# A change to a kernel

A Trainium2 kernel in Tile for eight cores. Each change is traced through the code before it is run; then its result is given, and at the end why.

## The inputs

From the reference program:

~~~python
D_MODEL = 2048
BATCH = 1
SEQ = 256
DEPTH = 2
N_A_LAYERS = DEPTH // 2
N_B_LAYERS = DEPTH - N_A_LAYERS
CONV_WIDTH = 31
CONV_DIM = D_MODEL
HEAD_DIM = 128
N_HEADS = D_MODEL // HEAD_DIM
ATTN_DIM = N_HEADS * HEAD_DIM
DILATED_GROUPS = ((128, 1), (512, 4), (2048, 16))
N_GROUPS = len(DILATED_GROUPS)
BLOCK = 128
N_BUCKETS = 32
MAX_EXACT = N_BUCKETS // 2
MAX_DISTANCE = 2048
EPS = 1e-6
kernel_name = "yoco_conformer_dilated_hybrid"
_drawn_inputs = setup_float32
def setup_float32(seed: int = 0) -> dict:
    key = jax.random.key(0)
    ks = jax.random.split(key, 16)
    f32 = jnp.float32
    D, E = D_MODEL, CONV_DIM
    nrm = lambda k, shape, scale: jax.random.normal(k, shape, f32) * scale
    return {
        "x": nrm(ks[0], (BATCH, SEQ, D), 1.0),
        "a_norm": 1.0 + nrm(ks[1], (N_A_LAYERS, D), 0.02),
        "a_w_in": nrm(ks[2], (N_A_LAYERS, D, 3 * E), D ** -0.5),
        "a_conv_w": nrm(ks[3], (N_A_LAYERS, CONV_WIDTH, E), CONV_WIDTH ** -0.5),
        "a_conv_b": nrm(ks[4], (N_A_LAYERS, E), 0.02),
        "a_ln_g": 1.0 + nrm(ks[5], (N_A_LAYERS, E), 0.02),
        "a_ln_b": nrm(ks[6], (N_A_LAYERS, E), 0.02),
        "a_w_out": nrm(ks[7], (N_A_LAYERS, E, D), E ** -0.5),
        "kv_norm": 1.0 + nrm(ks[8], (D,), 0.02),
        "w_kv": nrm(ks[9], (D, 2 * N_GROUPS * ATTN_DIM), D ** -0.5),
        "b_norm": 1.0 + nrm(ks[10], (N_B_LAYERS, D), 0.02),
        "b_w_in": nrm(ks[11], (N_B_LAYERS, D, (N_GROUPS + 1) * ATTN_DIM), D ** -0.5),
        "b_w_out": nrm(ks[12], (N_B_LAYERS, ATTN_DIM, D), ATTN_DIM ** -0.5),
        "rel_bias": nrm(ks[13], (N_BUCKETS, N_HEADS), 0.2),
        "final_norm": 1.0 + nrm(ks[14], (D,), 0.02),
    }
def setup_float32(seed=0):
    import zlib
    import numpy as np
    out = dict(_drawn_inputs(seed))
    spreads = {}
    factors = {'a_norm': 5.271,
     'a_conv_b': 3.67,
     'a_ln_g': 6.616,
     'a_ln_b': 7.917,
     'kv_norm': 8.0,
     'b_norm': 8.0,
     'rel_bias': 3.376,
     'final_norm': 2.785}
    for name, (base, spread) in spreads.items():
        noise = np.random.default_rng([zlib.crc32(name.encode()), seed]).standard_normal(out[name].shape)
        drawn = base * np.exp(spread * noise) if base else spread * noise
        out[name] = __import__('jax').numpy.asarray(drawn.astype(out[name].dtype))
    for name, factor in factors.items():
        out[name] = (out[name] * factor).astype(out[name].dtype)
    return out
def setup_inputs():
    return {k: jnp.asarray(v).astype(jnp.bfloat16) for k, v in setup_float32(0).items()}
~~~

## The kernel

This version passes the check below. Parts that the changes do not touch are left out, as marked.

~~~python
import math
import ml_dtypes
import numpy as np
from concourse import bass, mybir
BF = mybir.dt.bfloat16
HF = mybir.dt.float16
F32 = mybir.dt.float32
ACT = mybir.ActivationFunctionType
ALU = mybir.AluOpType
AX = mybir.AxisListType
ENG = mybir.EngineType
D = 2048
S = 256
KT = 16
TAPS = 31
PAD = TAPS - 1
EPS = 1e-6
HD = 128
NG = 3
NEG = -1.0e30
GROUP = [list(range(8))]
ALL = ("core_a", "core_b", "hbm")
def input_shard_spec():
    return {
        "a_conv_w": (None, None, ALL),
        "a_conv_b": (None, ALL),
# ... lines 27 to 35 left out
def _bucket(d):
    if d < 16:
        return d
    v = np.float32(math.log(d / 16.0) / math.log(2048 / 16) * 16)
    return min(16 + int(v), 31)
def _tables():
    onehot = np.zeros((32, 384), np.float32)
    mask = np.zeros((2, NG, 384), np.float32)
    for x in range(384):
        d = 255 - x
        if d >= 0:
            onehot[_bucket(d), x] = 1.0
        for g, (win, dil) in enumerate(((128, 1), (512, 4), (2048, 16))):
            ok = d >= 0 and d % dil == 0 and d // dil <= win // dil
            mask[:, g, x] = 0.0 if ok else NEG
    return onehot, mask
def kernel(tc, ins, outs):
    nc = tc.nc
# ... lines 54 to 57 left out
    with (
        tc.tile_pool(name="cst", bufs=1) as cst,
        tc.tile_pool(name="wts", bufs=8) as wts,
        tc.tile_pool(name="act", bufs=1) as sb,
        tc.tile_pool(name="tmp", bufs=2) as tmp,
        tc.tile_pool(name="drm", bufs=1, space=bass.MemoryType.DRAM) as drm,
        tc.tile_pool(name="ps", bufs=3, space=bass.MemoryType.PSUM) as ps,
        tc.tile_pool(name="psb", bufs=2, space=bass.MemoryType.PSUM) as psb,
        tc.tile_pool(name="pso", bufs=1, space=bass.MemoryType.PSUM) as pso,
    ):
        st_all = sb.tile([8, 2, 2, 256], BF, name="st_all")
        y_all = sb.tile([128, 2, 8, 2, 128], HF, name="y_all")
        ss_all = sb.tile([8, 2, 2, 128], BF, name="ss_all")
        xk_all = sb.tile([128, 2, 8, 2, 128], HF, name="xk_all")
        xb_all = sb.tile([128, 2, 8, 2, 128], HF, name="xb_all")
        o_all = y_all
        f_all = xk_all[:].rearrange("p h r c f -> p h r (c f)").bitcast(BF)
        fs_all = sb.tile([128, 2, 8, 1], F32, name="fs_all")
        with (
            tc.manual_schedule(engines={ENG.PE, ENG.Activation, ENG.DVE}),
            tc.collective(
                replica_groups=GROUP,
                shared_outs=[st_all[:], y_all[:], ss_all[:], xk_all[:], xb_all[:], fs_all[:]],
                sems=24,
            ) as cc,
        ):
            sems = list(cc.sems)
            def bcast(out_ap, in_ap, pattern):
                sem = sems.pop(0)
                inc = cc.remote_dma_broadcast_einops(out_ap, in_ap, remote_sem=sem, repeat=pattern)
                trig = cc.last_trigger
                cc.wait_inc(sem, inc, acquire=[out_ap])
                return trig
            def after(inst, dep):
                tc.add_manual_dep(
                    inst.ins,
                    dep.ins.name,
                    mybir.DependencyInfo(mybir.DependencyClass.Sync, mybir.DependencyReason.DATA),
                    reason="dma pacing",
                )
            g = nc.gpsimd
            rows = cst.tile([16, 128], BF, name="rows")
            rows_c = cst.tile([64, 128], BF, name="rows_c")
            pid = nc.sync.partition_id()
            x_d = ins["x"].rearrange("o (t p) d -> p (o t) d", p=128)
            xin = [tmp.tile([128, D], BF, tag="xs", bufs=3, name="xin%d" % h) for h in range(2)]
# ... lines 104 to 106 left out
            rows_p = cst.tile([16, 128], BF, name="rows_p")
            nc.vector.memset(rows_p[:], 0.0)
            def wload(name, view, parts=2, dep=None):
                t = wts.tile([128, KT, 256], BF, tag="w", name=name)
                v = view.rearrange("(k p) e -> p k e", p=128)
                n = KT // parts
                for i in range(parts):
                    di = nc.sync.dma_start(out=t[:, i * n:(i + 1) * n, :], in_=v[:, i * n:(i + 1) * n, :])
                    if dep is not None:
                        after(di, dep)
                return t
            def colsl(w, part):
                return w[:, bass.ds(pid * 256 + part * D, 256)]
            class Halves:
                def __init__(self, name, view):
                    self.t = wts.tile([128, KT, 256], BF, tag="w", name=name)
                    self.v = view.rearrange("(k p) e -> p k e", p=128)
                def __getitem__(self, i):
                    return self.t[i]
                def load(self, i, dep=None, parts=2):
                    n = KT // parts
                    di = nc.sync.dma_start(out=self.t[:, i * n:(i + 1) * n, :], in_=self.v[:, i * n:(i + 1) * n, :])
                    if dep is not None:
                        after(di, dep)
            a_w = ins["a_w_in"][0]
            w_b = Halves("w_b", colsl(a_w, 1))
            w_b.load(0, parts=4)
            nc.sync.dma_start(out=rows[0:16, :], in_=ins["a_norm"][0, :].rearrange("(k p) -> k p", p=128))
            nc.scalar.dma_start(out=rows_c[0:62, :], in_=ins["a_conv_w"][0].rearrange("i (c p) -> (i c) p", p=128))
            for i in range(1, 4):
                w_b.load(i, parts=4)
            w_a = wload("w_a", colsl(a_w, 0), 4)
            for i, nm in enumerate(("a_conv_b", "a_ln_g", "a_ln_b", "kv_norm", "b_norm")):
                v = ins[nm][0, :] if nm != "kv_norm" else ins[nm][:]
                nc.sync.dma_start(out=rows_p[2 * i:2 + 2 * i, :], in_=v.rearrange("(k p) -> k p", p=128))
# ... lines 142 to 144 left out
            idb = cst.tile([128, 128], BF, name="idb")
# ... lines 146 to 149 left out
            idf = cst.tile([128, 128], F32, name="idf")
            g.tensor_copy(idf[:], idb[:])
            xr = sb.tile([128, 2, 256], BF, name="xr")
            nc.sync.dma_start(out=xr[:], in_=ins["x"][:, :, bass.ds(pid * 256, 256)].rearrange("o (t p) d -> p (o t) d", p=128))
            oh = cst.tile([32, 384], BF, name="oh")
            nc.sync.dma_start(out=oh[:], in_=oh_d[:, :])
            rb = cst.tile([32, 2], BF, name="rb")
            nc.sync.dma_start(out=rb[:], in_=ins["rel_bias"][:, :])
            mk = cst.tile([2 * NG, 384], F32, name="mk")
            nc.sync.dma_start(out=mk[:], in_=mask_d.rearrange("a b f -> (a b) f"))
            gf = cst.tile([128, 256], BF, name="gf")
            nc.sync.dma_start(out=gf[:], in_=ins["final_norm"][:].partition_broadcast(128))
            jrev = cst.tile([128, 128], BF, name="jrev")
            nc.sync.dma_start(out=jrev[:], in_=jrev_d[:, :])
            w_oa = wts.tile([128, KT, 256], BF, tag="w", name="w_oa")
            oa_v = ins["a_w_out"][0].rearrange("(k p) e -> p k e", p=128)
            nc.sync.dma_start(out=w_oa[:, 0:8, :], in_=oa_v[:, 0:8, :])
            w_kv = ins["w_kv"]
            w_v = [Halves("w_v%d" % i, colsl(w_kv, 2 * i + 1)) for i in range(NG)]
            w_v[0].load(0)
            idh = cst.tile([128, 128], HF, name="idh")
            g.tensor_copy(idh[:], idf[:])
            wz_t = cst.tile([128, 512], BF, name="wz_t")
            nc.vector.memset(wz_t[:], 0.0)
            epsb = cst.tile([128, 1], F32, name="epsb")
            nc.vector.memset(epsb[:], EPS)
            mean_c = cst.tile([128, 1], BF, name="mean_c")
            nc.vector.memset(mean_c[:], 1.0 / D)
            mean_h = cst.tile([128, 1], HF, name="mean_h")
            nc.vector.memset(mean_h[:], 1.0 / D)
            ones8 = cst.tile([8, 128], BF, name="ones8")
            nc.vector.memset(ones8[:], 1.0)
            onesb = cst.tile([128, 128], BF, name="onesb")
            nc.vector.memset(onesb[:], 1.0)
            sc_bc = sb.tile([128, 2, 256], F32, name="sc_bc")
            rbA = sb.tile([128, 2, 128], F32, name="rbA")
            sci_tok = sb.tile([128, 2], F32, name="sci_tok")
            pw = pso.tile([128, 512], F32, tag="po", name="pw")
            def warm(n, m):
                for i in range(n):
                    nc.tensor.matmul(pw[:, 0:m], wz_t[:, 0:128], wz_t[:, 0:m], start=True, stop=True)
            warm(8, 512)
            def rstd_from(out, ms, tmp_tile):
                nc.scalar.activation(tmp_tile, ms, ACT.Ln, bias=epsb[:], scale=1.0)
                nc.scalar.activation(out, tmp_tile, ACT.Exp, scale=-0.5)
            def sg1(e, in_, **kw):
                nc.scalar.activation(e, in_, ACT.Exp, scale=-1.0, **kw)
            def sg2(e):
                nc.vector.tensor_scalar(e, e, 1e18, 1.0, ALU.min, ALU.add)
            def sg3(e):
                nc.scalar.activation(e, e, ACT.Ln)
                nc.scalar.activation(e, e, ACT.Exp, scale=-1.0)
            def sigmoid(e, in_):
                sg1(e, in_)
                sg2(e)
                sg3(e)
            prm_a = cst.tile([128, 96], F32, name="prm_a")
            prm = cst.tile([128, 16], F32, name="prm")
            hT = sb.tile([128, 2, KT, 128], HF, tag="hT", name="hT")
            rss = []
            xss = []
            def x_sq(h, ssa, q, on_act, cs=None):
                cs = cs or slice(q * 512, (q + 1) * 512)
                sq = tmp.tile([128, 512], BF, tag="sqj%d" % on_act, name="sq")[:, 0:cs.stop - cs.start]
                if on_act:
                    nc.scalar.activation(sq, xin[h][:, cs], ACT.Square, scale=D ** -0.5, accum_out=ssa[:, q:q + 1])
                else:
                    nc.vector.scalar_tensor_tensor(
                        sq, xin[h][:, cs], 1.0 / D, xin[h][:, cs], ALU.mult, ALU.mult, accum_out=ssa[:, q:q + 1]
                    )
            def x_rs(h, ssa):
                ss = tmp.tile([128, 1], F32, tag="ss", name="ss")
                nc.vector.reduce_sum(ss[:], ssa[:], axis=AX.X)
                rs = tmp.tile([128, 1], F32, tag="rs", name="rs")
                rstd_from(rs[:], ss[:], ss[:])
                rss.append(rs)
                return rs
            def x_diag(rs):
                dd = tmp.tile([128, 2, 128], BF, tag="dd", name="dd")
                nc.vector.tensor_scalar(dd[:, 0, :], idf[:], rs[:], None, ALU.mult)
                nc.vector.scalar_tensor_tensor(dd[:, 1, :], idf[:], rs[:], dd[:, 0, :], ALU.mult, ALU.subtract)
                return dd
            def x_scale(h):
                rs = rss[h]
                sc = tmp.tile([128, 2], F32, tag="sc", name="sc")
                nc.vector.tensor_scalar(sc[:, 0:1], rs[:], 1.0, None, ALU.min)
                nc.vector.reciprocal(sc[:, 1:2], sc[:, 0:1])
                nc.vector.tensor_copy(sci_tok[:, h:h + 1], sc[:, 1:2])
            def x_xs(h, qs, on_act=()):
                xs, rs = xss[h], rss[h]
                for q in qs:
                    cs = slice(q * 512, (q + 1) * 512)
                    if q in on_act:
                        nc.scalar.mul(xs[:, cs], xin[h][:, cs], rs[:])
                    else:
                        nc.vector.tensor_scalar(xs[:, cs], xin[h][:, cs], rs[:], None, ALU.mult)
            def x_tr(h, qs, on_act=(), big=()):
                for q in qs:
                    if q in big:
                        pt = psb.tile([128, 4, 4, 128], HF, tag="big", name="pt")[:, 0]
                    else:
                        pt = ps.tile([128, 4, 128], HF, tag="pj", name="pt")
# ... lines 252 to 265 left out
            dg = cst.tile([128, 2, TAPS, 128], BF, name="dg")
            pa = ps.tile([128, 512], BF, tag="pj", name="pa")
# ... lines 268 to 270 left out
            ssa0 = tmp.tile([128, 5], F32, tag="ssa0", bufs=1, name="ssa0")
# ... lines 272 to 279 left out
            xss.append(tmp.tile([128, D], HF, tag="xs", bufs=3, name="xs0"))
            x_xs(0, (0, 2, 1, 3), (2, 3))
            ssa1 = tmp.tile([128, 4], F32, tag="ssa", name="ssa")
# ... lines 283 to 294 left out
            u = sb.tile([128, 2, PAD + S], HF, name="u")
            nc.vector.memset(u[:, :, 0:PAD], 0.0)
            def newA():
                return ps.tile([128, 2, 128], F32, tag="pj", name="pA")
            def projA(p, w, h, ks=range(KT)):
                ks = list(ks)
                for k in ks:
                    for ct in range(2):
                        nc.tensor.matmul(
                            p[:, ct, :],
                            w[:, k, ct * 128:(ct + 1) * 128],
                            hT[:, h, k, :],
                            start=(k == 0 and ct == 0),
                            stop=(k == KT - 1 and ct == 1),
                        )
            def newE():
                return tmp.tile([128, 2, 128], F32, tag="eb", bufs=3, name="e")
            def u_mul(h, p, sg):
                for ct in range(2):
                    nc.vector.tensor_tensor(
                        u[:, ct, PAD + h * 128:PAD + (h + 1) * 128], p[:, ct, :], sg[:, ct, :], ALU.mult
                    )
            c_sb = sb.tile([128, 2, 2, 128], HF, name="c_sb")
            csq = sb.tile([128, 2, 2, 128], BF, name="csq")
# ... lines 319 to 326 left out
            def params():
                pr = ps.tile([128, 512], BF, tag="pj", name="pr")
                nc.tensor.transpose(pr[:, 0:16], rows_p[:], idb[0:16, 0:16])
                nc.vector.tensor_copy(prm[:], pr[:, 0:16])
                nc.vector.tensor_scalar(prm[:, 10:12], prm[:, 4:6], -1.0, None, ALU.mult)
            def conv(h, cts=(0, 1)):
                for ct in cts:
                    p = ps.tile([128, 512], F32, tag="pj", name="pc")
# ... lines 335 to 344 left out
            def stats(h):
                p = psb.tile([128, 1024], F32, tag="big", name="pst")
                for ct in range(2):
                    nc.tensor.matmul(p[0:1, 0:128], mean_h[:], c_sb[:, h, ct, :], start=(ct == 0), stop=(ct == 1))
                for ct in range(2):
                    nc.tensor.matmul(p[0:1, 128:256], mean_c[:], csq[:, h, ct, :], start=(ct == 0), stop=(ct == 1))
                return p
            def hl(p, n, mark):
                st = tmp.tile([1, 2, n], BF, tag="st%d" % n, name="st")
                marks[mark] = nc.scalar.copy(st[:, 0, :], p[0:1, 0:n])
                nc.vector.tensor_tensor(st[:, 1, :], p[0:1, 0:n], st[:, 0, :], ALU.subtract)
                return st
            def stats_send(h, p):
                st = hl(p, 256, "e1%d" % h)
                trig["e1%d" % h] = bcast(
                    st_all[:, h].rearrange("p a f -> p (a f)"), st[:].rearrange("p a f -> p (a f)"), "R p f -> S (R p) f"
                )
            def ln_mm(h):
                p = pso.tile([128, 2, 128], F32, tag="po", name="pl")
                for i in range(2):
                    nc.tensor.matmul(
                        p[:].rearrange("p a b -> p (a b)"), ones8[:], st_all[:, h, i, :], start=(i == 0), stop=(i == 1)
                    )
                return p
            def ln_rs(h, p, mid=None):
                d = tmp.tile([128, 2, 128], F32, tag="d", name="d")
                va = tmp.tile([128, 128], F32, tag="va", name="va")
                nc.scalar.activation(va[:], p[:, 0, :], ACT.Square)
                nc.vector.tensor_tensor(va[:], p[:, 1, :], va[:], ALU.subtract)
                nc.vector.tensor_scalar(va[:], va[:], 0.0, None, ALU.max)
                if mid is not None:
                    mid()
                rstd_from(va[:], va[:], va[:])
                nc.vector.tensor_tensor(
                    d[:], c_sb[:, h, :, :], p[:, 0:1, :].to_broadcast([128, 2, 128]), ALU.subtract
                )
                return d, va
            def ln_x(h, d, va, e, mid=None):
                for ct in range(2):
                    nc.vector.scalar_tensor_tensor(d[:, ct, :], d[:, ct, :], lg(ct), va[:], ALU.mult, ALU.mult)
                    sg1(e[:, ct, :], d[:, ct, :], bias=nlb(ct))
                    if ct == 0 and mid is not None:
                        mid()
            def ez_den(e):
                nc.vector.tensor_scalar(e, e, 4.0e9, 1.0, ALU.min, ALU.add)
            def ln_y(h, d, e, ez, pz, mid=None):
                q = tmp.tile([128, 2, 128], F32, tag="q", name="q")
                y = tmp.tile([128, 2, 128], HF, tag="y", name="y")
                for ct in range(2):
                    ez_den(e[:, ct, :])
                    nc.vector.tensor_tensor(e[:, ct, :], e[:, ct, :], ez[:, ct, :], ALU.mult)
                    sg3(e[:, ct, :])
                for ct in range(2):
                    nc.vector.scalar_tensor_tensor(q[:, ct, :], d[:, ct, :], lb(ct), pz[:, ct, :], ALU.add, ALU.mult)
                if mid is not None:
                    mid()
                for ct in range(2):
                    yi = nc.vector.tensor_tensor(y[:, ct, :], q[:, ct, :], e[:, ct, :], ALU.mult)
                    marks.setdefault("e2%d" % h, yi)
                    trig["e2%d" % h] = bcast(y_all[:, h, :, ct, :], y[:, ct, :], "R p f -> S p R f")
            x1T = sb.tile([128, 2, S], F32, name="x1T")
            xres = sb.tile([128, 2, S], F32, name="xres")
            bsrc = sb.tile([128, 2, 2, 128], HF, name="bsrc")
            def prep_s(h, dd):
                p = psb.tile([128, 1024], F32, tag="big", name="psc")
                for i in range(2):
                    nc.tensor.matmul(p[:, 0:128], onesb[:], dd[:, i, :], start=(i == 0), stop=(i == 1))
                nc.scalar.copy(rbA[:, h, :], p[:, 0:128])
            def prep_c(h):
                x_scale(h)
                nc.vector.tensor_scalar(sc_bc[:, h, 0:128], rbA[:, h, :], 1.0, None, ALU.min)
                nc.vector.reciprocal(sc_bc[:, h, 128:256], sc_bc[:, h, 0:128])
            def prep_x():
                pt = psb.tile([128, 2, 2, 128], BF, tag="big", name="px")
                for h in range(2):
                    for ct in range(2):
                        nc.tensor.transpose(pt[:, ct, h, :], xr[:, h, ct * 128:(ct + 1) * 128], idb[:])
                nc.vector.tensor_copy(xres[:].rearrange("p c (h f) -> p c h f", h=2), pt[:])
            KORD = list(range(0, KT, 2)) + list(range(1, KT, 2))
            def outA(h, ct):
                p = ps.tile([128, 512], F32, tag="pj", name="pO")
                for k in KORD:
                    nc.tensor.matmul(
                        p[:, 0:128],
                        w_oa[:, k, ct * 128:(ct + 1) * 128],
                        y_all[:, h, k // 2, k % 2, :],
                        start=(k == KORD[0]),
                        stop=(k == KORD[-1]),
                    )
                return p
            def outA_ev(h, ct, p, sq):
                hs = slice(h * 128, (h + 1) * 128)
                ksrc = tmp.tile([128, 128], HF, tag="ksrc", name="ksrc")
                nc.vector.tensor_tensor(x1T[:, ct, hs], p[:, 0:128], xres[:, ct, hs], ALU.add)
                nc.vector.scalar_tensor_tensor(
                    ksrc[:], x1T[:, ct, hs], gk(ct), sc_bc[:, h, 0:128], ALU.mult, ALU.mult
                )
                trig["e3%d" % h] = bcast(xk_all[:, h, :, ct, :], ksrc[:], "R p f -> S p R f")
                nc.scalar.activation(sq[:, ct, :], x1T[:, ct, hs], ACT.Square)
                nc.vector.scalar_tensor_tensor(
                    bsrc[:, h, ct, :], x1T[:, ct, hs], gb(ct), sc_bc[:, h, 0:128], ALU.mult, ALU.mult
                )
            def e3b(h):
                trig["e3b%d" % h] = bcast(xb_all[:, h], bsrc[:, h], "R p c f -> S p R c f")
            def ssx(h, sq):
                p = psb.tile([128, 1024], F32, tag="big", name="pss")
                for ct in range(2):
                    nc.tensor.matmul(p[0:1, 0:128], mean_c[:], sq[:, ct, :], start=(ct == 0), stop=(ct == 1))
                st = hl(p, 128, "e3s%d" % h)
                trig["e3s%d" % h] = bcast(
                    ss_all[:, h].rearrange("p a f -> p (a f)"), st[:].rearrange("p a f -> p (a f)"), "R p f -> S (R p) f"
                )
            rbc = sb.tile([128, S], F32, name="rbc")
            rtok = sb.tile([128, 2], F32, name="rtok")
            def rstdB(h):
                p = pso.tile([128, 512], F32, tag="po", name="pr")
                for i in range(2):
                    nc.tensor.matmul(p[:, 0:128], ones8[:], ss_all[:, h, i, :], start=(i == 0), stop=False)
                for i in range(2):
                    nc.tensor.matmul(p[:, 128:129], ss_all[:, h, i, :], ones8[:, 0:1], start=False, stop=(i == 1))
                l1 = tmp.tile([128, 129], F32, tag="l1", name="l1")
                rstd_from(l1[:], p[:, 0:129], l1[:])
                nc.vector.tensor_tensor(rtok[:, h:h + 1], l1[:, 128:129], sci_tok[:, h:h + 1], ALU.mult)
                nc.vector.tensor_tensor(rbc[:, h * 128:(h + 1) * 128], l1[:, 0:128], sc_bc[:, h, 128:256], ALU.mult)
            v_sb = sb.tile([128, 2, NG, 256], BF, name="v_sb")
            def mmV(gi, h):
                p = ps.tile([128, 512], F32, tag="pj", name="pV")
                for k in KORD:
                    nc.tensor.matmul(
                        p[:, 0:256], xk_all[:, h, k // 2, k % 2, :], w_v[gi][:, k, :], start=(k == KORD[0]), stop=(k == KORD[-1])
                    )
                return p
            def evV(gi, h, p):
                nc.scalar.mul(v_sb[:, h, gi, :], p[:, 0:256], rtok[:, h:h + 1])
            def projT(w, src, hd):
                p = ps.tile([128, 512], F32, tag="pj", name="pT")
                for k in KORD:
                    nc.tensor.matmul(
                        p[:, 0:256],
                        w[:, k, hd * 128:(hd + 1) * 128],
                        src[:, :, k // 2, k % 2, :],
                        start=(k == KORD[0]),
                        stop=(k == KORD[-1]),
                    )
                return p
            brev = []
            def bias_rb():
                rb3 = cst.tile([32, 2, NG], BF, name="rb3")
                nc.vector.tensor_copy(rb3[:], rb[:].unsqueeze(2).to_broadcast([32, 2, NG]))
                return rb3
            def bias_mm(rb3):
                pb = psb.tile([128, 1024], F32, tag="big", name="pb")
                nc.tensor.matmul(pb[0:2 * NG, 0:384], rb3[:].rearrange("p a b -> p (a b)"), oh[:], start=True, stop=True)
                return pb
            def bias_row(pb):
                brow = cst.tile([2 * NG, 384], BF, name="brow")
                nc.vector.tensor_tensor(brow[:], mk[:], pb[0:2 * NG, 0:384], ALU.add)
                bd = drm.tile([2 * NG, 384], BF, name="bd")
                nc.sync.dma_start(out=bd[:], in_=brow[:])
                return bd
            def bias_load(bd, dep):
                bt = cst.tile([128, 2, NG, 256], BF, name="brev")
                src = bass.AP(bd[:].tensor, bd[:].offset, [[1, 128], [384, 6], [1, 256]])
                after(g.dma_start(out=bt[:].rearrange("p a b f -> p (a b) f"), in_=src), dep)
                brev.append(bt)
            def mmK(hd, h):
                p = ps.tile([128, 512], F32, tag="pj", name="pK")
                for k in KORD:
                    nc.tensor.matmul(
                        p[:, 0:128],
                        w_k[0][:, k, hd * 128:(hd + 1) * 128],
                        xk_all[:, h, k // 2, k % 2, :],
                        start=(k == KORD[0]),
                        stop=(k == KORD[-1]),
                    )
                return p
            def evK(hd, h, p):
                hs = slice(h * 128, (h + 1) * 128)
                nc.vector.tensor_tensor(kT[:, hd, 0, hs], p[:, 0:128], rbc[:, hs], ALU.mult)
            b_w = ins["b_w_in"][0]
            w_k = [None] * NG
            p_b0 = newA()
            projA(p_b0, w_b, 0, [0, 1, 2, 3, 4, 5, 6, 7, 8, 9, 10, 11, 12, 13, 14, 15])
# ... lines 528 to 538 left out
            xss.append(tmp.tile([128, D], HF, tag="xs", bufs=3, name="xs1"))
# ... lines 540 to 544 left out
            x_tr(1, (2,))
            after(nc.sync.dma_start(out=w_oa[:, 8:16, :], in_=oa_v[:, 8:16, :]), marks["e10"])
            for w, i in ((w_v[0], 1), (w_v[1], 0), (w_v[1], 1), (w_v[2], 0)):
                w.load(i, marks["e10"])
            p_z = newA()
            projA(p_z, w_z, 0)
# ... lines 551 to 562 left out
            ln_x(0, d, va, e_y)
            sg2(e_b1[:])
            sg3(e_b1[:])
            p_a1 = newA()
            projA(p_a1, w_a, 1)
            pb = bias_mm(rb3)
            ln_y(0, d, e_y, e_z, p_z, mid=lambda: u_mul(1, p_a1, e_b1))
            w_v[2].load(1, marks["e20"])
            w_k[0] = Halves("w_k0", colsl(w_kv, 0))
            w_k[0].load(0, marks["e20"])
            prep_x()
            bd = bias_row(pb)
# ... lines 575 to 578 left out
            sq0 = tmp.tile([128, 2, 128], BF, tag="sqx", name="sqx")
# ... lines 580 to 590 left out
            d, va = ln_rs(1, pl)
            w_k[0].load(1, marks["e3s0"])
            w_k[1] = Halves("w_k1", colsl(w_kv, 2))
            w_k[1].load(0, marks["e3s0"])
            projA(p_z, w_z, 1, range(8, 16))
            e_y = newE()
            e_z = newE()
            sg1(e_z[:], p_z[:])
            ln_x(1, d, va, e_y)
            ez_den(e_z[:])
            ln_y(1, d, e_y, e_z, p_z)
            prep_c(1)
            w_k[1].load(1, marks["e21"])
            kqT = sb.tile([128, 2, 2, NG, S], HF, tag="hT", name="kqT")
            kT = kqT[:, 0]
            qT = kqT[:, 1]
            pv0 = mmV(0, 0)
            rstdB(0)
# ... lines 609 to 612 left out
            sq1 = tmp.tile([128, 2, 128], BF, tag="sqx", name="sqx")
# ... lines 614 to 621 left out
            dep = trig["e31"]
            w_k[2] = wload("w_k2", colsl(w_kv, 4), dep=dep)
            w_q = [wload("w_q%d" % gi, colsl(b_w, gi), dep=dep) for gi in range(NG)]
            w_zb = wload("w_zb", colsl(b_w, NG), dep=dep)
            w_ob = wload("w_ob", ins["b_w_out"][0], dep=dep)
            bias_load(bd, dep)
            szB = sb.tile([128, 2, S], F32, name="szB")
            y2 = sb.tile([128, 2, 2, 128], HF, name="y2")
            def projK(gi, hd):
                p = projT(w_k[gi], xk_all, hd)
                nc.vector.tensor_tensor(kT[:, hd, gi, :], p[:, 0:256], rbc[:], ALU.mult)
            def projQ(gi, hd):
                p = projT(w_q[gi], xb_all, hd)
                nc.vector.scalar_tensor_tensor(qT[:, hd, gi, :], p[:, 0:256], HD ** -0.5, rbc[:], ALU.mult, ALU.mult)
            def projZ(hd, t):
                ts = slice(t * 128, (t + 1) * 128)
                p = ps.tile([128, 512], F32, tag="pj", name="pZ")
                for k in KORD:
                    nc.tensor.matmul(
                        p[:, 0:128],
                        w_zb[:, k, hd * 128:(hd + 1) * 128],
                        xb_all[:, t, k // 2, k % 2, :],
                        start=(k == KORD[0]),
                        stop=(k == KORD[-1]),
                    )
                return p
            def z1(t, p):
                zz = tmp.tile([128, 128], F32, tag="zz", name="zz")
                nc.vector.tensor_tensor(zz[:], p[:, 0:128], rbc[:, t * 128:(t + 1) * 128], ALU.mult)
                e = tmp.tile([128, 128], F32, tag="ez", name="ez")
                sg1(e[:], zz[:])
                return zz, e
            def z2(hd, t, zz, e):
                nc.vector.tensor_tensor(szB[:, hd, t * 128:(t + 1) * 128], zz[:], e[:], ALU.mult)
            def att_s(hd, t):
                n = 128 * (t + 1)
                s = psb.tile([128, 1024], F32, tag="big", name="s")
                ts = slice(t * 128, (t + 1) * 128)
                banks = [[0, 1], [2]] if t == 1 else [[0, 1, 2]]
                for gs in banks:
                    lo, hi = gs[0], gs[-1] + 1
                    nc.tensor.matmul(s[:, lo * n:hi * n], jrev[:], brev[0][:, hd, lo:hi, 256 - n:256], start=True, stop=False)
                    for gi in gs:
                        nc.tensor.matmul(
                            s[:, gi * n:(gi + 1) * n], qT[:, hd, gi, ts], kT[:, hd, gi, 0:n], start=False, stop=(gi == gs[-1])
                        )
                nm = tmp.tile([128, 1], F32, tag="nm", name="nm")
                nc.vector.reduce_max(nm[:], s[:, 0:NG * n], axis=AX.X, negate=True)
                return t, s, nm
            def att_e(t, s, nm):
                n = 128 * (t + 1) * NG
                pe = tmp.tile([128, 768], BF, tag="pe", name="pe")
                den = tmp.tile([128, 1], F32, tag="den", name="den")
                nc.scalar.activation(pe[:, 0:n], s[:, 0:n], ACT.Exp, bias=nm[:], accum_out=den[:])
                return pe, den
            def att_d(pe, den):
                rd = tmp.tile([128, 1], F32, tag="rd", name="rd")
                nc.vector.reciprocal(rd[:], den[:])
                dr = tmp.tile([128, 128], BF, tag="dr", name="dr")
                nc.vector.tensor_scalar(dr[:], idb[:], rd[:], None, ALU.mult)
                return pe, dr
            def att_t(t, pe, dr, mid=None):
                nblk = NG * (t + 1)
                ptp = psb.tile([128, 2, 512], F32, tag="big", name="ptp")
                hb = (nblk + 1) // 2
                pts = [tmp.tile([128, 384], BF, tag="pts%d" % i, name="pts") for i in range(2)]
                for b in range(nblk):
                    nc.tensor.matmul(
                        ptp[:, b // hb, (b % hb) * 128:(b % hb + 1) * 128],
                        pe[:, b * 128:(b + 1) * 128],
                        dr[:],
                        start=True,
                        stop=True,
                    )
                if mid is not None:
                    mid()
                nc.vector.tensor_copy(pts[0][:, 0:hb * 128], ptp[:, 0, 0:hb * 128])
                nc.scalar.copy(pts[1][:, 0:(nblk - hb) * 128], ptp[:, 1, 0:(nblk - hb) * 128])
                return pts
            def att_o(hd, t, pts, po):
                nb = t + 1
                hb = (NG * nb + 1) // 2
                for b in range(NG * nb):
                    gi, kb = b // nb, b % nb
                    nc.tensor.matmul(
                        po[:, t * 128:(t + 1) * 128],
                        v_sb[:, kb, gi, hd * 128:(hd + 1) * 128],
                        pts[b // hb][:, (b % hb) * 128:(b % hb + 1) * 128],
                        start=(b == 0),
                        stop=(b == NG * nb - 1),
                    )
            def att_y(hd, t, po):
                ts = slice(t * 128, (t + 1) * 128)
                nc.vector.tensor_tensor(y2[:, t, hd, :], po[:, ts], szB[:, hd, ts], ALU.mult)
            def send_y(hd, t):
                bcast(o_all[:, t, :, hd, :], y2[:, t, hd, :], "R p f -> S p R f")
            xhl = sb.tile([128, 2, 2, S], BF, name="xhl")
            g.tensor_copy(xhl[:, 0], x1T[:])
            g.tensor_tensor(xhl[:, 1], x1T[:], xhl[:, 0], ALU.subtract)
            def x1tok(h):
                for ct in range(2):
                    for i in range(2):
                        nc.tensor.matmul(
                            pf[h][:, ct * 128:(ct + 1) * 128],
                            xhl[:, i, ct, h * 128:(h + 1) * 128],
                            idb[:],
                            start=(ct == 0 and i == 0),
                            stop=False,
                        )
            p = mmV(0, 1)
            rstdB(1)
            evV(0, 1, p)
            for gi in (1, 2):
                evV(gi, 1, mmV(gi, 1))
            for hd in range(2):
                evK(hd, 1, mmK(hd, 1))
            for gi in (1, 2):
                projK(gi, 0)
            for gi in range(NG):
                projQ(gi, 0)
            def outB(h, hd):
                for r in range(8):
                    nc.tensor.matmul(
                        pf[h][:, 0:256],
                        o_all[:, h, r, hd, :],
                        w_ob[:, 2 * r + hd, :],
                        start=False,
                        stop=(hd == 1 and r == 7),
                    )
            x2g = sb.tile([128, 2, 256], BF, name="x2g")
            fs = sb.tile([128, 2, 1], F32, name="fs")
            a00 = att_e(*att_s(0, 0))
            a01 = att_e(*att_s(0, 1))
            a00 = att_d(*a00)
            projK(1, 1)
            a01 = att_d(*a01)
            t00 = att_t(0, *a00)
            projK(2, 1)
            t01 = att_t(1, *a01)
            po = pso.tile([128, 512], F32, tag="po", name="po0")
            att_o(0, 0, t00, po)
            projQ(0, 1)
            att_o(0, 1, t01, po)
            projQ(1, 1)
            projQ(2, 1)
            z00 = z1(0, projZ(0, 0))
            sg2(z00[1][:])
            sg3(z00[1][:])
            a10 = att_s(1, 0)
            a11 = att_s(1, 1)
            a10 = att_e(*a10)
            z2(0, 0, *z00)
            att_y(0, 0, po)
            send_y(0, 0)
            a11 = att_e(*a11)
            pz01 = projZ(0, 1)
            pz10 = projZ(1, 0)
            pz11 = projZ(1, 1)
            a10 = att_d(*a10)
            z01 = z1(1, pz01)
            a11 = att_d(*a11)
            z10 = z1(0, pz10)
            sg2(z01[1][:])
            sg3(z01[1][:])
            sg2(z10[1][:])
            ptA = psb.tile([128, 2, 512], F32, tag="big", name="ptA")
            ptB = psb.tile([128, 2, 512], F32, tag="big", name="ptB")
            def att_tb(pe, dr, blocks, dst):
                for i, b in enumerate(blocks):
                    nc.tensor.matmul(
                        dst[:, i * 128:(i + 1) * 128], pe[:, b * 128:(b + 1) * 128], dr[:], start=True, stop=True
                    )
            def pts_tile(i):
                return tmp.tile([128, 384], BF, tag="pts%d" % i, name="pts")
            att_tb(*a10, (0, 1, 2), ptA[:, 0])
            att_tb(*a11, (0, 1, 2), ptA[:, 1])
            att_tb(*a11, (3, 4, 5), ptB[:, 0])
            q10 = pts_tile(0)
            nc.scalar.copy(q10[:], ptA[:, 0, 0:384])
            sg3(z10[1][:])
            z2(0, 1, *z01)
            att_y(0, 1, po)
            send_y(0, 1)
            z11 = z1(1, pz11)
            t11 = [pts_tile(0), pts_tile(1)]
            nc.vector.tensor_copy(t11[0][:], ptA[:, 1, 0:384])
            nc.scalar.copy(t11[1][:], ptB[:, 0, 0:384])
            t10 = [q10[:, 0:256], q10[:, 256:384]]
            sg2(z11[1][:])
            sg3(z11[1][:])
            z2(1, 0, *z10)
            pf = [ps.tile([128, 512], F32, tag="pj", name="pF%d" % h) for h in range(2)]
            x1tok(0)
            x1tok(1)
            po1 = pso.tile([128, 512], F32, tag="po", name="po1")
            att_o(1, 0, t10, po1)
            att_y(1, 0, po1)
            send_y(1, 0)
            z2(1, 1, *z11)
            outB(0, 0)
            po2 = ps.tile([128, 512], F32, tag="pj", name="po2")
            att_o(1, 1, t11, po2)
            att_y(1, 1, po2)
            send_y(1, 1)
            outB(1, 0)
            outB(0, 1)
            outB(1, 1)
            f_hv = f_all.rearrange("p h r (c f) -> p h r c f", c=2)
            for h in range(2):
                nc.vector.tensor_tensor(x2g[:, h, :], pf[h][:, 0:256], gf[:], ALU.mult)
                jk = tmp.tile([128, 256], BF, tag="jk", name="jk")
                nc.scalar.activation(jk[:], pf[h][:, 0:256], ACT.Square, scale=D ** -0.5, accum_out=fs[:, h, :])
                bcast(f_hv[:, h, :, 0, :], x2g[:, h, 0:128], "R p f -> S p R f")
                bcast(fs_all[:, h], fs[:, h, :], "R p f -> S p R f")
                bcast(f_hv[:, h, :, 1, :], x2g[:, h, 128:256], "R p f -> S p R f")
            o_d = outs[0].rearrange("o (t p) d -> p (o t) d", p=128)
            for h in range(2):
                sf = tmp.tile([128, 1], F32, tag="sf", name="sf")
                nc.vector.reduce_sum(sf[:], fs_all[:, h, :, 0], axis=AX.X)
                rstd_from(sf[:], sf[:], sf[:])
                ot = tmp.tile([128, 8, 256], BF, tag="xs", bufs=3, name="ot")
                for r in (0, 4):
                    nc.vector.tensor_scalar(ot[:, r:r + 4], f_all[:, h, r:r + 4], sf[:], None, ALU.mult)
                    nc.sync.dma_start(
                        out=o_d[:, h, r * 256:(r + 4) * 256], in_=ot[:, r:r + 4].rearrange("p r f -> p (r f)")
                    )
~~~

## The check

Each version is built for the chip and then run in the instruction-level simulator with its race detector on. The run must end, and the outputs must be finite and agree with the reference within bounds. A version can fail by a data race, a semaphore race, a deadlock, NaN or inf, wrong values, a read of memory that it has not written, or a refusal by the build. The simulator fills memory that was never written with NaN and refuses most reads of bytes that still belong to an earlier tile. Tile gives a tile its slot at its first write; tiles of one tag take their slots in the order in which the code first writes them, while other ready work may be reordered; a deadlock over slots is found when the kernel is built.

## Change 1, to the kernel above

~~~diff
--- before.py
+++ after.py
@@ -78,7 +78,7 @@
             tc.collective(
                 replica_groups=GROUP,
                 shared_outs=[st_all[:], y_all[:], ss_all[:], xk_all[:], xb_all[:], fs_all[:]],
-                sems=24,
+                sems=23,
             ) as cc,
         ):
             sems = list(cc.sems)
@@ -591,7 +591,6 @@
             d, va = ln_rs(1, pl)
             w_k[0].load(1, marks["e3s0"])
             w_k[1] = Halves("w_k1", colsl(w_kv, 2))
-            w_k[1].load(0, marks["e3s0"])
             projA(p_z, w_z, 1, range(8, 16))
             e_y = newE()
             e_z = newE()
@@ -600,6 +599,7 @@
             ez_den(e_z[:])
             ln_y(1, d, e_y, e_z, p_z)
             prep_c(1)
+            w_k[1].load(0, marks["e21"])
             w_k[1].load(1, marks["e21"])
             kqT = sb.tile([128, 2, 2, NG, S], HF, tag="hT", name="kqT")
             kT = kqT[:, 0]
@@ -630,21 +630,23 @@
             def projK(gi, hd):
                 p = projT(w_k[gi], xk_all, hd)
                 nc.vector.tensor_tensor(kT[:, hd, gi, :], p[:, 0:256], rbc[:], ALU.mult)
-            def projQ(gi, hd):
-                p = projT(w_q[gi], xb_all, hd)
-                nc.vector.scalar_tensor_tensor(qT[:, hd, gi, :], p[:, 0:256], HD ** -0.5, rbc[:], ALU.mult, ALU.mult)
-            def projZ(hd, t):
-                ts = slice(t * 128, (t + 1) * 128)
-                p = ps.tile([128, 512], F32, tag="pj", name="pZ")
+            def proj_half(w, hd, t):
+                p = ps.tile([128, 512], F32, tag="pj", name="pH")
                 for k in KORD:
                     nc.tensor.matmul(
                         p[:, 0:128],
-                        w_zb[:, k, hd * 128:(hd + 1) * 128],
+                        w[:, k, hd * 128:(hd + 1) * 128],
                         xb_all[:, t, k // 2, k % 2, :],
                         start=(k == KORD[0]),
                         stop=(k == KORD[-1]),
                     )
                 return p
+            def projQ(gi, hd, t):
+                ts = slice(t * 128, (t + 1) * 128)
+                p = proj_half(w_q[gi], hd, t)
+                nc.vector.scalar_tensor_tensor(qT[:, hd, gi, ts], p[:, 0:128], HD ** -0.5, rbc[:, ts], ALU.mult, ALU.mult)
+            def projZ(hd, t):
+                return proj_half(w_zb, hd, t)
             def z1(t, p):
                 zz = tmp.tile([128, 128], F32, tag="zz", name="zz")
                 nc.vector.tensor_tensor(zz[:], p[:, 0:128], rbc[:, t * 128:(t + 1) * 128], ALU.mult)
@@ -680,39 +682,27 @@
                 dr = tmp.tile([128, 128], BF, tag="dr", name="dr")
                 nc.vector.tensor_scalar(dr[:], idb[:], rd[:], None, ALU.mult)
                 return pe, dr
-            def att_t(t, pe, dr, mid=None):
-                nblk = NG * (t + 1)
-                ptp = psb.tile([128, 2, 512], F32, tag="big", name="ptp")
-                hb = (nblk + 1) // 2
-                pts = [tmp.tile([128, 384], BF, tag="pts%d" % i, name="pts") for i in range(2)]
-                for b in range(nblk):
+            def att_tb(pe, dr, blocks, dst):
+                for i, b in enumerate(blocks):
                     nc.tensor.matmul(
-                        ptp[:, b // hb, (b % hb) * 128:(b % hb + 1) * 128],
-                        pe[:, b * 128:(b + 1) * 128],
-                        dr[:],
-                        start=True,
-                        stop=True,
-                    )
-                if mid is not None:
-                    mid()
-                nc.vector.tensor_copy(pts[0][:, 0:hb * 128], ptp[:, 0, 0:hb * 128])
-                nc.scalar.copy(pts[1][:, 0:(nblk - hb) * 128], ptp[:, 1, 0:(nblk - hb) * 128])
-                return pts
+                        dst[:, i * 128:(i + 1) * 128], pe[:, b * 128:(b + 1) * 128], dr[:], start=True, stop=True
+                    )
+            def pts_tile(i):
+                return tmp.tile([128, 384], BF, tag="pts%d" % i, name="pts")
             def att_o(hd, t, pts, po):
                 nb = t + 1
-                hb = (NG * nb + 1) // 2
                 for b in range(NG * nb):
                     gi, kb = b // nb, b % nb
                     nc.tensor.matmul(
-                        po[:, t * 128:(t + 1) * 128],
+                        po[:, hd * 128:(hd + 1) * 128],
                         v_sb[:, kb, gi, hd * 128:(hd + 1) * 128],
-                        pts[b // hb][:, (b % hb) * 128:(b % hb + 1) * 128],
+                        pts[b // 3][:, (b % 3) * 128:(b % 3 + 1) * 128],
                         start=(b == 0),
                         stop=(b == NG * nb - 1),
                     )
             def att_y(hd, t, po):
                 ts = slice(t * 128, (t + 1) * 128)
-                nc.vector.tensor_tensor(y2[:, t, hd, :], po[:, ts], szB[:, hd, ts], ALU.mult)
+                nc.vector.tensor_tensor(y2[:, t, hd, :], po[:, hd * 128:(hd + 1) * 128], szB[:, hd, ts], ALU.mult)
             def send_y(hd, t):
                 bcast(o_all[:, t, :, hd, :], y2[:, t, hd, :], "R p f -> S p R f")
             xhl = sb.tile([128, 2, 2, S], BF, name="xhl")
@@ -737,8 +727,6 @@
                 evK(hd, 1, mmK(hd, 1))
             for gi in (1, 2):
                 projK(gi, 0)
-            for gi in range(NG):
-                projQ(gi, 0)
             def outB(h, hd):
                 for r in range(8):
                     nc.tensor.matmul(
@@ -750,81 +738,85 @@
                     )
             x2g = sb.tile([128, 2, 256], BF, name="x2g")
             fs = sb.tile([128, 2, 1], F32, name="fs")
-            a00 = att_e(*att_s(0, 0))
+            def big():
+                return psb.tile([128, 2, 512], F32, tag="big", name="ptp")
+            for gi in (1, 2):
+                projK(gi, 1)
+            for hd in range(2):
+                for gi in range(NG):
+                    projQ(gi, hd, 0)
+            a00 = att_s(0, 0)
+            a10 = att_s(1, 0)
+            a00 = att_e(*a00)
+            a10 = att_e(*a10)
+            a00 = att_d(*a00)
+            z00 = z1(0, projZ(0, 0))
+            a10 = att_d(*a10)
+            sg2(z00[1][:])
+            z10 = z1(0, projZ(1, 0))
+            sg3(z00[1][:])
+            sg2(z10[1][:])
+            projQ(0, 0, 1)
+            pt0 = big()
+            att_tb(*a00, (0, 1, 2), pt0[:, 0])
+            att_tb(*a10, (0, 1, 2), pt0[:, 1])
+            t00 = pts_tile(0)
+            t10 = pts_tile(1)
+            nc.scalar.copy(t00[:], pt0[:, 0, 0:384])
+            nc.scalar.copy(t10[:], pt0[:, 1, 0:384])
+            sg3(z10[1][:])
+            z2(0, 0, *z00)
+            projQ(1, 0, 1)
+            z2(1, 0, *z10)
+            po = pso.tile([128, 512], F32, tag="po", name="po0")
+            att_o(0, 0, [t00], po)
+            att_o(1, 0, [t10], po)
+            for hd in range(2):
+                att_y(hd, 0, po)
+            bcast(o_all[:, 0], y2[:, 0], "R p h f -> S p R h f")
+            projQ(2, 0, 1)
+            projQ(0, 1, 1)
             a01 = att_e(*att_s(0, 1))
-            a00 = att_d(*a00)
-            projK(1, 1)
+            projQ(1, 1, 1)
             a01 = att_d(*a01)
-            t00 = att_t(0, *a00)
-            projK(2, 1)
-            t01 = att_t(1, *a01)
-            po = pso.tile([128, 512], F32, tag="po", name="po0")
-            att_o(0, 0, t00, po)
-            projQ(0, 1)
+            projQ(2, 1, 1)
+            pt1 = big()
+            att_tb(*a01, (0, 1, 2), pt1[:, 0])
+            att_tb(*a01, (3, 4, 5), pt1[:, 1])
+            t01 = [pts_tile(0), pts_tile(1)]
+            nc.vector.tensor_copy(t01[0][:], pt1[:, 0, 0:384])
+            nc.scalar.copy(t01[1][:], pt1[:, 1, 0:384])
+            a11 = att_s(1, 1)
+            z01 = z1(1, projZ(0, 1))
+            po = pso.tile([128, 512], F32, tag="po", name="po1")
             att_o(0, 1, t01, po)
-            projQ(1, 1)
-            projQ(2, 1)
-            z00 = z1(0, projZ(0, 0))
-            sg2(z00[1][:])
-            sg3(z00[1][:])
-            a10 = att_s(1, 0)
-            a11 = att_s(1, 1)
-            a10 = att_e(*a10)
-            z2(0, 0, *z00)
-            att_y(0, 0, po)
-            send_y(0, 0)
             a11 = att_e(*a11)
-            pz01 = projZ(0, 1)
-            pz10 = projZ(1, 0)
-            pz11 = projZ(1, 1)
-            a10 = att_d(*a10)
-            z01 = z1(1, pz01)
-            a11 = att_d(*a11)
-            z10 = z1(0, pz10)
             sg2(z01[1][:])
             sg3(z01[1][:])
-            sg2(z10[1][:])
-            ptA = psb.tile([128, 2, 512], F32, tag="big", name="ptA")
-            ptB = psb.tile([128, 2, 512], F32, tag="big", name="ptB")
-            def att_tb(pe, dr, blocks, dst):
-                for i, b in enumerate(blocks):
-                    nc.tensor.matmul(
-                        dst[:, i * 128:(i + 1) * 128], pe[:, b * 128:(b + 1) * 128], dr[:], start=True, stop=True
-                    )
-            def pts_tile(i):
-                return tmp.tile([128, 384], BF, tag="pts%d" % i, name="pts")
-            att_tb(*a10, (0, 1, 2), ptA[:, 0])
-            att_tb(*a11, (0, 1, 2), ptA[:, 1])
-            att_tb(*a11, (3, 4, 5), ptB[:, 0])
-            q10 = pts_tile(0)
-            nc.scalar.copy(q10[:], ptA[:, 0, 0:384])
-            sg3(z10[1][:])
+            a11 = att_d(*a11)
+            z11 = z1(1, projZ(1, 1))
+            sg2(z11[1][:])
             z2(0, 1, *z01)
             att_y(0, 1, po)
             send_y(0, 1)
-            z11 = z1(1, pz11)
+            pt2 = big()
+            pt3 = big()
+            att_tb(*a11, (0, 1, 2), pt2[:, 0])
+            att_tb(*a11, (3, 4, 5), pt3[:, 0])
             t11 = [pts_tile(0), pts_tile(1)]
-            nc.vector.tensor_copy(t11[0][:], ptA[:, 1, 0:384])
-            nc.scalar.copy(t11[1][:], ptB[:, 0, 0:384])
-            t10 = [q10[:, 0:256], q10[:, 256:384]]
-            sg2(z11[1][:])
+            nc.vector.tensor_copy(t11[0][:], pt2[:, 0, 0:384])
+            nc.scalar.copy(t11[1][:], pt3[:, 0, 0:384])
             sg3(z11[1][:])
-            z2(1, 0, *z10)
+            z2(1, 1, *z11)
             pf = [ps.tile([128, 512], F32, tag="pj", name="pF%d" % h) for h in range(2)]
             x1tok(0)
+            outB(0, 0)
+            att_o(1, 1, t11, po)
+            att_y(1, 1, po)
+            send_y(1, 1)
+            outB(0, 1)
             x1tok(1)
-            po1 = pso.tile([128, 512], F32, tag="po", name="po1")
-            att_o(1, 0, t10, po1)
-            att_y(1, 0, po1)
-            send_y(1, 0)
-            z2(1, 1, *z11)
-            outB(0, 0)
-            po2 = ps.tile([128, 512], F32, tag="pj", name="po2")
-            att_o(1, 1, t11, po2)
-            att_y(1, 1, po2)
-            send_y(1, 1)
             outB(1, 0)
-            outB(0, 1)
             outB(1, 1)
             f_hv = f_all.rearrange("p h r (c f) -> p h r c f", c=2)
             for h in range(2):
~~~

### Trace

1. Hunks in order.
 - `sems=23` replaces `sems=24`.
 - `w_k[1].load(0, ...)` moves behind `prep_c(1)`, with mark `e21` in place of `e3s0`.
 - `projQ`/`projZ` share `proj_half`, tag "pj", 128 columns each; `projQ` takes `t`.
 - `att_t` goes; `att_tb` and `pts_tile` move up; `att_o`/`att_y` index `po` by `hd` instead of `t`.
 - The gi loop of `projQ` goes; `big()` is added (tag "big", two banks).
 - The tail is reordered: t=0 of both heads first, with one combined broadcast of `y2[:, 0]`; then t=1. `po2` in "pj" is gone, and `outB(0, 1)` now runs before `x1tok(1)`.

2. Semaphores. `sems.pop(0)` runs once per `bcast`. `stats_send` gives 2, `ln_y` 4, `outA_ev` 4, `e3b` 2 and `ssx` 2, which makes 14 (some call sites are left out; two halves and two `ct` each are assumed). The final loop gives 6. The old version had 4 `send_y`, total 24, which agrees with its constant. The new one has one combined, `send_y(0, 1)` and `send_y(1, 1)`: 14+3+6 = 23. Each semaphore still serves one broadcast.

3. Combined broadcast. `o_all[:, 0]` is [128, 8, 2, 128] and `y2[:, 0]` is [128, 2, 128], both HF. The pattern "R p h f -> S p R h f" has the form that `e3b` uses on equal shapes. Both heads' `att_y(hd, 0, po)` stand above it, so both columns of `y2[:, 0]` are written. The acquire covers all of `o_all[:, 0]`, which `outB(0, 0)` and `outB(0, 1)` read.

4. Weight move. Is `marks["e21"]` set by then? `ln_y(1, ...)` runs `marks.setdefault("e2%d" % h, yi)` before `prep_c(1)`; yes. Tag "w" has 8 slots; `w_k0` is the eighth tile if `w_z` is one, and `w_k1` the ninth, taking a slot such as `w_b`'s. Its first write now comes later, but still ahead of `w_k[2] = wload(...)`, so the order is kept. Its first reader is `projK(1, 0)`, and both halves are loaded before it in the code.

5. Later weights. Tiles 10 to 15 need the slots up to `w_v2`. The last three of those are freed by `mmV(0, 1)` through `mmV(2, 1)`. No PE instruction ahead of them reads `w_q`, `w_zb` or `w_ob`: the first is `projQ(0, 0, 0)`, after `mmV` and all `projK`. No cycle.

6. `qT` and `kT` before each score. The six `projQ(gi, hd, 0)` fill t=0 of both heads before `att_s(0, 0)` and `att_s(1, 0)`. For `att_s(0, 1)`: (0,0,1), (1,0,1), (2,0,1) are all above it. For `att_s(1, 1)`: (0,1,1), (1,1,1), (2,1,1) are above it. `kT` has gi 0 from `evK` and gi 1, 2 from `projK` of both heads. The half-0 `evK` calls lie in left-out lines that the diff does not touch. `rbc[:, ts]` is complete after `rstdB(1)`.

7. Tag "big", 2 slots.
 - s(0,0), s(1,0): each is freed by its `att_e`, both above `pt0`.
 - `pt0` is freed by the two ScalarE copies, above s(0,1)/`pt1`.
 - s(0,1) is freed by `att_e`, `pt1` by the `t01` copies, both above s(1,1).
 - `pt2` and `pt3` follow `att_e(*a11)`.
 At most two are live, and every release precedes the waiting write in code order. A cycle over these slots has no edge pointing forward.

8. Tag "pj", 3 slots. Each `proj_half` result is consumed at once by `projQ` or `z1`. The final `pf[0]` and `pf[1]` occupy two, and `po2` no longer needs a third. Tag "po", 1 slot: `po0` is last read by `att_y(1, 0, po)`, and `po1` is first written after that. The second `po` stays in place for `att_o(1, 1)`.

9. SBUF temporaries, 2 slots each.
 - `pe`/`dr`: (0,0), (1,0), then (0,1) after `att_tb(*a00)`, then (1,1) after `att_tb(*a10)`.
 - `nm`: two, both used before the third.
 - `zz`/`ez`: `z00`, `z10` are finished by `z2` before `z01`; `z11` is the second live one beside `z01`.
 - "pts0": `t00`, `t01[0]`, `t11[0]`; "pts1" likewise from `t10`. Each third tile comes after the `att_o` reading the first.

10. Block indices. t=0: `nb=1`, b=0,1,2 gives `pts[0]` columns 0, 128, 256 and gi=b. t=1: `nb=2`, b=0 gives gi 0, kb 0, `pts[0]`; b=3 gives gi 1, kb 1, `pts[1]` column 0; b=5 gives gi 2, kb 1, column 256. `att_tb` writes blocks 0-2 and 3-5 in that order. They match.

11. Does a `start` destroy a sum? `att_o(1, 0)` clears the bits of the `po0` bank after `att_o(0, 0)` has ended; the Trainium skill's PSUM page says only bits are cleared, so columns 0:128 keep their data. In `po1` the same holds, and `att_y(0, 1)` even precedes the second group. In `pf[0]`, `x1tok(0)` starts once and `outB(0, 0)`, `outB(0, 1)` follow without `start`; `att_o(1, 1)` in between is in another bank. Nothing in that bank clears the bits midway.

12. Bank sharing between engines. `pt1[:, 0]` goes to VectorE and `pt1[:, 1]` to ScalarE: different banks. `att_y(0, 1)` against `att_o(1, 1)` shares the `po1` bank, within one tile whose same-bank accesses Tile serializes. `pf[0]` read against `x1tok(1)` writing `pf[1]`: different tiles, different banks.

13. Sigmoids. `z00` and `z10` get `sg1`, `sg2`, `sg3` before their `z2`; `z01` and `z11` too. `szB` for (0,0), (1,0), (0,1), (1,1) is each written ahead of its `att_y`.

14. Remote overwrite of `y_all[:, 0]` by `o_all[:, 0]`: could a peer still be in `outA(0, ct)`? A sender has passed `projK`, which reads `xk_all` for h=1 from every rank. In the visible form those come from `outA_ev(1, ct)`, behind `outA(0, ct)` on the peer's PE, if the left-out calls go half by half. For `y_all[:, 1]`, the ct=1 part of `xk_all` h=1 implies `outA(1, 1)` is done.

15. Remote overwrite of `xk_all` by `f_all`. This is the changed ordering: `outB(0, 1)` used to stand behind `outB(1, 0)`, which waited on `o_all[:, 1]`. Now the h=0 result may leave once `o_all[:, 0]` has arrived from all ranks. Does a peer still read `xk_all`? Its combined send comes after `att_o`, on a PE that had already passed `mmV`, `mmK` and, through the added loop `projK(gi, 1)`, every `projK`. The Trainium skill's TensorE page states that matmuls complete in program order, so those reads are over. `projQ` of t=1 reads `xb_all`, which nothing overwrites. Closed.

16. Cross-core wait cycle? `outB(0, 0)` blocks PE until all ranks send h=0; each sends it before reaching its own `outB(0, 0)`. No rank needs `o_all[:, 1]` before it has sent its own part (1,1).

17. Operands. `projQ` uses one PSUM input and SBUF `rbc`; copies from PSUM go to SBUF BF. `big` as a parameter in `x_tr` is local, so the new function does not disturb it. No SBUF tile grows.

18. Forecast. No fault is found. The riskiest access is the earlier h=0 broadcast into `f_hv`, over `xk_all`; the hoisted `projK(gi, 1)` ahead of the combined send closes it. A pass is expected.

Verdict before the run: it passes the check (chance of passing: 90 in 100).

### Result

The version passed the check.

## Why change 1 passed

A near version read memory that it had not written, or went out of bounds:

~~~text
concourse.bass_interp.WorkerFailure: Worker process crashed during simulation: 1 (exit code 1), 2 (exit code 1), 3 (exit code 1), 4 (exit code 1), 5 (exit code 1), 6 (exit code 1), 7 (exit code 1), 8 (exit code 1)
Worker 1 raised RuntimeError: Attempt to read data for sbuf tensor kqT_886 (id: 100) accessed memory that's potentially conflicting with
- hT_213 (line 208, id: 44)
(The other workers' errors are in this exception's `raised`, and on stderr.)
~~~

From that version to this one:

~~~diff
--- before.py
+++ after.py
@@ -741,4 +741,6 @@
             def big():
                 return psb.tile([128, 2, 512], F32, tag="big", name="ptp")
+            for gi in (1, 2):
+                projK(gi, 1)
             for hd in range(2):
                 for gi in range(NG):
~~~

`kqT` takes the slot that `hT` held (`sb`, one buffer, tag "hT"), so every region of `kT` has to be written before a score matmul reads it. Change 1 removes the old separate calls `projK(1, 1)` and `projK(2, 1)` and moves head 1's first score, `att_s(1, 0)`, up beside `att_s(0, 0)`. That matmul reads `kT[:, hd, gi, 0:n]` with hd 1, n 128 and gi 0, 1, 2. Group 0 comes from `evK`. Groups 1 and 2 of head 1 come only from `for gi in (1, 2): projK(gi, 1)`, which stands above both scores.

The near version lacks exactly those two lines, so nothing writes `kT[:, 1, 1]` or `kT[:, 1, 2]`. Its message names a read of `kqT_886` that conflicts with `hT_213`: bytes still belonging to the earlier tile. The first such read is likely the gi 1 matmul of `att_s(1, 0)`; the message names no instruction.

The deciding rule is the checker's, shown by the message: most reads of bytes that still belong to an earlier tile are refused, this one among them. On a chip the scores would use leftover bytes in the unwritten regions (not run).

The trace in hindsight. The forecast was right. Step 6 decided it: "gi 1, 2 from `projK` of both heads", placed before each score. Step 15 used the same loop for a different risk, the reads of `xk_all` before `f_all` overwrites it. Step 18 ranked that overwrite as riskiest, though the near run broke on the `kT` writes.

Recounted: 14 + 3 + 6 = 23 broadcasts, six `projQ` calls for t=0, and weight tiles 10 to 15.

Steps 2, 4, 6 and 14 lean on left-out call sites, `w_z` or the half-0 `evK` calls. The pass settles the semaphore count and the slot order for the checker. It does not show that the remote overwrites in steps 14 and 15 are safe on a chip.

To carry over. When scores are moved ahead or projection calls are regrouped, list for each score read the head, group and columns, and find the call that writes each one beforehand, above all where the tile reuses another tile's slot.
